# A change to a kernel

A Trainium2 kernel in Tile for eight cores. Each change is traced through the code before it is run; then its result is given, and at the end why.

## The reference

~~~python
import math
import jax, jax.numpy as jnp
from jax import lax
import numpy as np
D_MODEL = 1024
BATCH = 1
SEQ = 512
DEPTH = 2
N_MIXERS = 2
HEAD_DIM = 64
V_DIM = 2 * HEAD_DIM
N_HEADS = D_MODEL // V_DIM
QK_WIDTH = N_HEADS * 2 * HEAD_DIM
V_WIDTH = N_HEADS * V_DIM
ROT_DIM = HEAD_DIM // 4
ROPE_THETA = 500000.0
Q_BLOCK = 128
CONV_WIDTH = 3
CONV_DIM = D_MODEL
D_FF = 4 * D_MODEL
EPS = 1e-6
N_ATTN = (DEPTH + 1) // 2
N_CONV = DEPTH // 2
kernel_name = "hybrid_diffattn_shortconv_sandwich"
def rmsnorm(x, g):
    xf = x.astype(jnp.float32)
    y = xf * lax.rsqrt(jnp.mean(xf * xf, axis=-1, keepdims=True) + EPS)
    return (y * g.astype(jnp.float32)).astype(x.dtype)
def rope_tables(seq_len):
    pos = jnp.arange(seq_len, dtype=jnp.float32)
    inv_freq = ROPE_THETA ** (-jnp.arange(0, ROT_DIM, 2, dtype=jnp.float32) / ROT_DIM)
    ang = pos[:, None] * inv_freq[None, :]
    return jnp.cos(ang), jnp.sin(ang)
def apply_partial_rope(t, cos, sin):
    half = ROT_DIM // 2
    x1 = t[..., :half].astype(jnp.float32)
    x2 = t[..., half:ROT_DIM].astype(jnp.float32)
    c = cos[None, :, None, None, :]
    s = sin[None, :, None, None, :]
    rot = jnp.concatenate([x1 * c - x2 * s, x2 * c + x1 * s], axis=-1).astype(t.dtype)
    return jnp.concatenate([rot, t[..., ROT_DIM:]], axis=-1)
def lambda_init_fn(layer_idx):
    return 0.8 - 0.6 * math.exp(-0.3 * layer_idx)
def diff_attention(x, w_qkv, w_o, lq1, lk1, lq2, lk2, subln_g, lambda_init):
    B, S, _ = x.shape
    qkv = x @ w_qkv
    q = qkv[..., :QK_WIDTH].reshape(B, S, N_HEADS, 2, HEAD_DIM)
    k = qkv[..., QK_WIDTH:2 * QK_WIDTH].reshape(B, S, N_HEADS, 2, HEAD_DIM)
    v = qkv[..., 2 * QK_WIDTH:].reshape(B, S, N_HEADS, V_DIM)
    cos, sin = rope_tables(S)
    q = apply_partial_rope(q, cos, sin) * (HEAD_DIM ** -0.5)
    k = apply_partial_rope(k, cos, sin)
    lam = (jnp.exp(jnp.sum(lq1.astype(jnp.float32) * lk1.astype(jnp.float32)))
           - jnp.exp(jnp.sum(lq2.astype(jnp.float32) * lk2.astype(jnp.float32)))
           + lambda_init)
    n_blocks = S // Q_BLOCK
    qb = q.reshape(B, n_blocks, Q_BLOCK, N_HEADS, 2, HEAD_DIM).transpose(1, 0, 2, 3, 4, 5)
    k32 = k.astype(jnp.float32)
    key_pos = jnp.arange(S)
    def block(args):
        q_i, i = args
        s = jnp.einsum('bqhcd,bkhcd->bhcqk', q_i.astype(jnp.float32), k32)
        q_pos = i * Q_BLOCK + jnp.arange(Q_BLOCK)
        mask = key_pos[None, :] <= q_pos[:, None]
        s = jnp.where(mask, s, -jnp.inf)
        p = jax.nn.softmax(s, axis=-1)
        a = p[:, :, 0] - lam * p[:, :, 1]
        return jnp.einsum('bhqk,bkhe->bqhe', a.astype(v.dtype), v)
    o = lax.map(block, (qb, jnp.arange(n_blocks)))
    o = o.transpose(1, 0, 2, 3, 4).reshape(B, S, N_HEADS, V_DIM)
    o = rmsnorm(o, subln_g) * (1.0 - lambda_init)
    return o.reshape(B, S, V_WIDTH) @ w_o
def short_conv(x, w_in, conv_w, w_out):
    h = x @ w_in
    b_gate = h[..., :CONV_DIM]
    c_gate = h[..., CONV_DIM:2 * CONV_DIM]
    u = c_gate * h[..., 2 * CONV_DIM:]
    up = jnp.pad(u, ((0, 0), (CONV_WIDTH - 1, 0), (0, 0)))
    S = x.shape[1]
    y = (conv_w[0] * up[:, 0:S] + conv_w[1] * up[:, 1:S + 1] + conv_w[2] * up[:, 2:S + 2])
    return (b_gate * y) @ w_out
def sq_relu_mlp(x, w_up, w_down):
    return jnp.square(jax.nn.relu(x @ w_up)) @ w_down
def setup_float32(seed: int = 0) -> dict:
    key = jax.random.key(0)
    ks = jax.random.split(key, 20)
    f32 = jnp.float32
    D = D_MODEL
    def nrm(k, shape, scale):
        return jax.random.normal(k, shape, f32) * scale
    return {
        "x": nrm(ks[0], (BATCH, SEQ, D), 1.0),
        "attn_w_qkv": nrm(ks[1], (N_ATTN, D, 2 * QK_WIDTH + V_WIDTH), D ** -0.5),
        "attn_w_o": nrm(ks[2], (N_ATTN, V_WIDTH, D), V_WIDTH ** -0.5),
        "attn_lambda_q1": nrm(ks[3], (N_ATTN, HEAD_DIM), 0.1),
        "attn_lambda_k1": nrm(ks[4], (N_ATTN, HEAD_DIM), 0.1),
        "attn_lambda_q2": nrm(ks[5], (N_ATTN, HEAD_DIM), 0.1),
        "attn_lambda_k2": nrm(ks[6], (N_ATTN, HEAD_DIM), 0.1),
        "attn_subln_g": 1.0 + nrm(ks[7], (N_ATTN, V_DIM), 0.02),
        "conv_w_in": nrm(ks[8], (N_CONV, D, 3 * CONV_DIM), D ** -0.5),
        "conv_w": nrm(ks[9], (N_CONV, CONV_WIDTH, CONV_DIM), CONV_WIDTH ** -0.5),
        "conv_w_out": nrm(ks[10], (N_CONV, CONV_DIM, D), CONV_DIM ** -0.5),
        "mlp_w_up": nrm(ks[11], (DEPTH, D, D_FF), D ** -0.5),
        "mlp_w_down": nrm(ks[12], (DEPTH, D_FF, D), D_FF ** -0.5),
        "norm_mixer_pre": 1.0 + nrm(ks[13], (DEPTH, D), 0.02),
        "norm_mixer_post": 1.0 + nrm(ks[14], (DEPTH, D), 0.02),
        "norm_mlp_pre": 1.0 + nrm(ks[15], (DEPTH, D), 0.02),
        "norm_mlp_post": 1.0 + nrm(ks[16], (DEPTH, D), 0.02),
    }
def reference_float32(x, attn_w_qkv, attn_w_o, attn_lambda_q1, attn_lambda_k1, attn_lambda_q2,
              attn_lambda_k2, attn_subln_g, conv_w_in, conv_w, conv_w_out, mlp_w_up,
              mlp_w_down, norm_mixer_pre, norm_mixer_post, norm_mlp_pre, norm_mlp_post):
    for i in range(DEPTH):
        h = rmsnorm(x, norm_mixer_pre[i])
        j = i // N_MIXERS
        if i % N_MIXERS == 0:
            m = diff_attention(h, attn_w_qkv[j], attn_w_o[j], attn_lambda_q1[j],
                               attn_lambda_k1[j], attn_lambda_q2[j], attn_lambda_k2[j],
                               attn_subln_g[j], lambda_init_fn(i))
        else:
            m = short_conv(h, conv_w_in[j], conv_w[j], conv_w_out[j])
        x = x + rmsnorm(m, norm_mixer_post[i])
        h = rmsnorm(x, norm_mlp_pre[i])
        x = x + rmsnorm(sq_relu_mlp(h, mlp_w_up[i], mlp_w_down[i]), norm_mlp_post[i])
    return x
_drawn_inputs = setup_float32
def setup_float32(seed=0):
    import zlib
    import numpy as np
    out = dict(_drawn_inputs(seed))
    spreads = {}
    factors = {'attn_lambda_q2': 64.0,
     'attn_subln_g': 7.956,
     'norm_mlp_pre': 2.735,
     'norm_mlp_post': 3.34,
     'norm_mixer_post': 2.91}
    for name, (base, spread) in spreads.items():
        noise = np.random.default_rng([zlib.crc32(name.encode()), seed]).standard_normal(out[name].shape)
        drawn = base * np.exp(spread * noise) if base else spread * noise
        out[name] = __import__('jax').numpy.asarray(drawn.astype(out[name].dtype))
    for name, factor in factors.items():
        out[name] = (out[name] * factor).astype(out[name].dtype)
    return out
def setup_inputs():
    return {k: jnp.asarray(v).astype(jnp.bfloat16) for k, v in setup_float32(0).items()}
def reference(**inputs):
    out = reference_float32(**{k: v.astype(jnp.float32) for k, v in inputs.items()})
    return jax.tree.map(lambda v: v.astype(jnp.bfloat16), out)
~~~

## The kernel

This version passes the check below.

~~~python
import math
import numpy as np
import concourse.bass as bass
from concourse import mybir
D = 1024
SEQ = 512
EPS = 1e-6
LAMBDA_INIT = 0.8 - 0.6 * math.exp(0.0)
ROT = 16
THETA = 500000.0
HEAD_DIM = 64
GROUPS = [list(range(8))]
AF = mybir.ActivationFunctionType
ALU = mybir.AluOpType
BF = mybir.dt.bfloat16
F32 = mybir.dt.float32
AX = mybir.AxisListType
def input_shard_spec():
    every = ("core_a", "core_b", "hbm")
    return {
        "mlp_w_up": (None, None, every),
        "mlp_w_down": (None, every, None),
        "conv_w": (None, None, every),
    }
def _np_bf16():
    import ml_dtypes
    return ml_dtypes.bfloat16
def kernel(tc, ins, outs):
    nc = tc.nc
    out = outs[0]
    ident_np = np.eye(128, dtype=np.float32)
    mask_np = np.where(np.arange(128)[None, :] > np.arange(128)[:, None], -1e30, 0.0)
    sel_np = (np.arange(128)[:, None] % 32 == np.arange(128)[None, :] % 32).astype(np.float32)
    pos = np.arange(SEQ, dtype=np.float32)
    inv = (np.float32(THETA) ** (-np.arange(0, ROT, 2, dtype=np.float32) / ROT)).astype(np.float32)
    ang = (pos[:, None] * inv[None, :]).astype(np.float32)
    cos, sin = np.cos(ang).T, np.sin(ang).T
    ctab, stab = np.ones((128, SEQ), np.float32), np.zeros((128, SEQ), np.float32)
    swap_np = np.zeros((128, 128), np.float32)
    for base in (0, HEAD_DIM):
        ctab[base : base + 8] = ctab[base + 8 : base + 16] = cos
        stab[base : base + 8], stab[base + 8 : base + 16] = -sin, sin
        for e in range(8):
            swap_np[base + e, base + 8 + e] = swap_np[base + 8 + e, base + e] = 1.0
    red_np = np.zeros((128, 2, 32), np.float32)
    for p in range(128):
        for T in range(2):
            red_np[p, T, 16 * T + p % 16] = 1.0
    cb_np = np.concatenate([ident_np, mask_np, swap_np, red_np.reshape(128, 64)], axis=1).astype(_np_bf16())
    ct_np = np.concatenate([ctab, stab], axis=1).astype(_np_bf16())
    cf_np = np.concatenate([sel_np, ident_np], axis=1)
    cb_dram = nc.inline_tensor(cb_np, name="const_bf")
    ct_dram = nc.inline_tensor(ct_np, name="const_rope")
    cf_dram = nc.inline_tensor(cf_np, name="const_f32")
    pid = nc.sync.partition_id()
    ET = mybir.EngineType
    with (
        tc.sbuf_pool(name="w", bufs=1) as wp,
        tc.sbuf_pool(name="work", bufs=2) as sp,
        tc.psum_pool(name="mm", bufs=7) as pmm,
        tc.psum_pool(name="keep", bufs=1) as pkeep,
        tc.manual_schedule(),
    ):
        def const_tile(shape, dt, name):
            return wp.tile(shape, dt, name=name)
        def bank(name, shape=(128, 512), dt=F32):
            return pmm.tile(list(shape), dt, name=name, tag="mm")
        def mm(*args, **kw):
            return nc.tensor.matmul(*args, **kw)
        def follow(d, inst):
            tc.add_manual_dep(
                d.ins, inst.ins.name,
                mybir.DependencyInfo(mybir.DependencyClass.Sync, mybir.DependencyReason.DATA),
                reason="loads keep pace with the work",
            )
        def load(dst, src, after=None):
            d = nc.sync.dma_start(out=dst, in_=src)
            for inst in after or ():
                follow(d, inst)
        mhalf = const_tile([128, 1], F32, "mhalf")
        nc.vector.memset(mhalf[:], -0.5)
        x_rows = ins["x"][0].rearrange("(c s) (q d) -> c q s d", c=2, q=4)
        def load_x(c):
            nc.sync.dma_start(out=xs[c][:], in_=x_rows[c][:, bass.ds(pid * 32, 32)])
        def load_qkv(s, after=None):
            load(
                wqkv[:, :, 128 * s : 128 * s + 128],
                ins["attn_w_qkv"][0].rearrange("(k p) f -> p k f", p=128)[:, :, bass.ds(pid * 128 + 1024 * s, 128)],
                after,
            )
        def load_gain_rows(w, n, eng=nc.sync):
            eng.dma_start(out=grow[w][:], in_=ins[n].rearrange("l (k p) -> (l k) p", p=128))
        xs = [const_tile([128, 256], BF, f"xs{c}") for c in range(2)]
        wqkv = const_tile([128, 8, 384], BF, "wqkv")
        grow = [const_tile([16, 128], BF, f"grow{w}") for w in range(2)]
        cb = const_tile([128, 448], BF, "cb")
        ident, maskb, swap = cb[:, 0:128], cb[:, 128:256], cb[:, 256:384]
        red = cb[:, 384:448].rearrange("p (T m) -> p T m", T=2)
        ct = const_tile([128, 2, SEQ], BF, "ct")
        cf = const_tile([128, 256], F32, "cf")
        sel, identf = cf[:, 0:128], cf[:, 128:256]
        nc.scalar.dma_start(out=cb[:], in_=cb_dram[:, :])
        nc.scalar.dma_start(out=cf[:], in_=cf_dram[:, :])
        load_gain_rows(0, "norm_mixer_pre", nc.scalar)
        warm = const_tile([128, 1], F32, "warm")
        nc.scalar.activation(warm[:], mhalf[:], AF.Exp)
        load_x(0)
        load_qkv(0)
        load_x(1)
        load_qkv(1)
        lamv = const_tile([128, 4, 64], BF, "lamv")
        for i, n in enumerate(("attn_lambda_q1", "attn_lambda_k1", "attn_lambda_q2", "attn_lambda_k2")):
            nc.sync.dma_start(out=lamv[:, i, :], in_=ins[n][0:1, :].broadcast_to([128, 64]))
        subg = const_tile([128, 1], BF, "subg")
        post = {n: const_tile([128, 2, 256], BF, n) for n in ("norm_mixer_post", "norm_mlp_post")}
        wo = const_tile([128, 8, 1024], BF, "wo")
        w_mix = [wo, wo]
        wup = [const_tile([128, 8, 512], BF, f"wup{l}") for l in range(2)]
        wdn = [const_tile([128, 4, 1024], BF, f"wdn{l}") for l in range(2)]
        win = const_tile([128, 8, 384], BF, "win")
        cw = const_tile([128, 3], BF, "cw")
        def post_gains(name):
            src = ins[name][:, :].rearrange("l (q c) -> q l c", q=4)
            for l in range(2):
                yield 0.2, (post[name][:, l, :], src[:, l].unsqueeze(1).broadcast_to([4, 32, 256]))
        def load_rows(t, src):
            n, width = t.shape[1], t.shape[2]
            step = 1024 // width
            for k in range(0, n, step):
                yield 0.78, (t[:, k : k + step], src.rearrange("(k p) f -> p k f", p=128)[:, k : k + step])
        def late_loads():
            rope = ct_dram[:, :].rearrange("p (a b) -> p a b", a=2)
            win_src = ins["conv_w_in"][0].rearrange("(k p) f -> p k f", p=128)
            wdn0 = list(load_rows(wdn[0], ins["mlp_w_down"][0]))
            wup1 = list(load_rows(wup[1], ins["mlp_w_up"][1]))
            wdn1 = list(load_rows(wdn[1], ins["mlp_w_down"][1]))
            wout = list(load_rows(wo, ins["conv_w_out"][0]))
            yield "agx0"
            yield 0.4, (ct[:, :, 0:256], rope[:, :, 0:256])
            yield 0.0, "rope0"
            yield 1.46, (
                wqkv[:, :, 256:384],
                ins["attn_w_qkv"][0].rearrange("(k p) f -> p k f", p=128)[:, :, bass.ds(pid * 128 + 2048, 128)],
            )
            yield 0.0, "v"
            yield "agx1"
            yield 0.4, (ct[:, :, 256:512], rope[:, :, 256:512])
            yield 0.0, "rope1"
            yield 0.08, (subg[:], ins["attn_subln_g"].rearrange("a e -> e a"))
            yield 0.04, (grow[1][:], ins["norm_mlp_pre"].rearrange("l (k p) -> (l k) p", p=128))
            yield 0.0, "gains"
            yield from load_rows(wo, ins["attn_w_o"][0])
            yield from post_gains("norm_mixer_post")
            yield 0.0, "mix0"
            yield "o0"
            yield from load_rows(wup[0], ins["mlp_w_up"][0])
            yield 0.0, "up0"
            yield from wdn0[0:1]
            yield "agm00"
            yield from wdn0[1:4]
            yield 0.0, "down0"
            yield "o1"
            yield from post_gains("norm_mlp_post")
            yield 0.0, "post"
            for s in range(3):
                for h in range(2):
                    yield 0.73, (
                        win[:, 4 * h : 4 * h + 4, 128 * s : 128 * s + 128],
                        win_src[:, 4 * h : 4 * h + 4, bass.ds(pid * 128 + 1024 * s, 128)],
                    )
            yield 0.2, (cw[:], ins["conv_w"][0].rearrange("k p -> p k"))
            yield 0.0, "conv"
            yield "rs0011"
            yield from wout
            yield 0.0, "mix1"
            yield "rb0"
            yield from wup1[0:3]
            yield "agc1"
            yield "y0"
            yield from wup1[3:4]
            yield 0.0, "up1"
            yield from wdn1[0:2]
            yield "rb1"
            yield from wdn1[2:4]
            yield 0.0, "down1"
        ag = [
            [[const_tile([128, 8, 128], BF, f"ag{s}{c}{j}") for j in range(2)] for c in range(2)] for s in range(3)
        ]
        agx = [[const_tile([128, 4, 8, 32], BF, f"agx{c}{j}") for j in range(2)] for c in range(2)]
        rb = [const_tile([128, 8, 32], F32, f"rb{c}") for c in range(2)]
        a2a = [[const_tile([128, 8, 32], BF, f"a2a{s}{c}") for c in range(2)] for s in range(2)]
        rs = [
            [[const_tile([128, 2, 512], BF, f"rs{l}{c}{h}") for h in range(2)] for c in range(2)] for l in range(2)
        ]
        fin = [const_tile([128, 8, 256], BF, f"fin{c}") for c in range(2)]
        shared = [t[:] for grp in (*(a for b in ag for a in b), *agx, rb, *a2a, *(a for b in rs for a in b), fin) for t in grp]
        zeros = const_tile([128, 512], BF, "zeros")
        nc.vector.memset(zeros[:], 0.0)
        keep = pkeep.tile([128, 512], F32, name="keep")
        ones = const_tile([32, 128], F32, "ones")
        nc.vector.memset(ones[:], 1.0)
        u = const_tile([128, 2 + SEQ], BF, "u")
        nc.vector.memset(u[:, 0:2], 0.0)
        gpre = const_tile([128, 2, 2, 8], F32, "gpre")
        lamp = const_tile([128, 2, 64], F32, "lamp")
        lamq = lamv[:].rearrange("p (a b) e -> p a b e", b=2)
        neglam = const_tile([128, 1], F32, "neglam")
        lamdiag = const_tile([128, 128], F32, "lamdiag")
        subg8 = const_tile([128, 1], F32, "subg8")
        cdiag = [const_tile([128, 128], BF, f"cd{k}") for k in range(3)]
        free = {"PE": 0.6, "ACT": 0.0, "DVE": 0.0, "POOL": 0.0, "DMA": 0.0}
        lag = {"PE": 0.2, "ACT": 0.08, "DVE": 0.08, "POOL": 0.08}
        now, end = [0.0], [0.0]
        events = {}
        procs = []
        running = [None]
        def spawn(gen, prio=0.0, wait=0.0, slack=0.0):
            procs.append({"g": gen, "t": max(now[0], end[0]) + wait, "e": None, "p": prio, "s": slack, "n": len(procs)})
        def spend(engine, dur):
            free[engine] = max(free[engine], now[0]) + dur
            end[0] = max(end[0], free[engine] + lag[engine])
        def idle(engine):
            return max(0.0, free[engine] - end[0])
        def then():
            now[0] = end[0]
        def sent(dur):
            free["DMA"] = max(free["DMA"], end[0] + 0.6) + dur
            return free["DMA"] + 0.5
        def mark(name, at=None):
            events[name] = end[0] if at is None else at
        def priority(x, slack=0.0):
            running[0]["p"], running[0]["s"] = x, slack
        def start_of(p):
            t = p["t"] if p["e"] is None else max(p["t"], events.get(p["e"], float("inf")))
            return max(t, free["PE"]) if p["p"] >= 1 else t
        def drive():
            live = list(procs)
            while live:
                p = min(live, key=lambda p: (start_of(p) + p["s"], p["p"], p["n"]))
                at = start_of(p)
                assert at < float("inf"), [p["e"] for p in live]
                while at - free["PE"] > (0.5 if at < 40 else 0.75):
                    mm(keep[:], zeros[:, 0:128], zeros[:], start=True, stop=True)
                    free["PE"] += 0.43 if free["PE"] < 4.5 else 0.27
                known = len(procs)
                now[0] = end[0] = at
                p["e"], running[0] = None, p
                try:
                    r = next(p["g"])
                except StopIteration:
                    live.remove(p)
                else:
                    p["t"] = end[0]
                    if isinstance(r, str):
                        p["t"], p["e"] = now[0], r
                    elif r is not None:
                        p["t"] += r
                live.extend(procs[known:])
        def small(name, n=1):
            return sp.tile([128, n], F32, name=name, bufs=6)
        def power(v, r=None):
            r = small("rstd") if r is None else r
            nc.gpsimd.tensor_tensor(r[:], v, mhalf[:], ALU.pow)
            spend("POOL", 0.51)
            return r
        def square_sum(src, n=256, scale=1.0):
            junk = sp.tile([128, n], BF, name=f"junk{n}", bufs=1 if n > 256 else 2)
            ss = small("ss")
            nc.scalar.activation(junk[:], src, AF.Square, scale=scale, accum_out=ss[:])
            spend("ACT", 0.2 + n * 0.00085)
            return ss
        def same_token(ss):
            ps = bank("pss")
            mm(ps[:, 0:1], sel, ss[:], start=True, stop=True)
            spend("PE", 0.14)
            return ps[:, 0:1]
        def prescale(a, name):
            a2 = const_tile([128, 1], F32, name + "q")
            nc.vector.tensor_scalar(a2[:], a[:], a[:], 1.0 / D, ALU.mult, ALU.mult)
            spend("DVE", 0.13)
            return a, a2
        def cores(ap):
            return ap.rearrange("p (R t) -> p R t", R=8)
        def gathered(slots, q, j):
            return slots[j][:].rearrange("p R (q r) -> p q R r", q=4)[:, q]
        def every(c, q, j):
            return agx[c][j][:, q].rearrange("p R r -> p (R r)")
        KK = [(q, j) for j in range(2) for q in range(4)]
        def transpose_gains(w):
            gp = bank("pg", (128, 512), BF)
            nc.tensor.transpose(gp[:, 0:16], grow[w][:], ident[0:16, 0:16])
            spend("PE", 0.1)
            yield
            nc.vector.tensor_copy(gpre[:, w].rearrange("p b c -> p (b c)"), gp[:, 0:16])
            spend("DVE", 0.1)
        def prepare():
            yield 3.0
            yield from transpose_gains(0)
            mark("gpre")
            yield max(0.0, 7.3 - now[0])
            nc.gpsimd.tensor_tensor(lamp[:], lamq[:, :, 0, :], lamq[:, :, 1, :], ALU.mult)
            lams = const_tile([128, 2], F32, "lams")
            nc.vector.tensor_reduce(lams[:], lamp[:], AX.X, ALU.add)
            spend("POOL", 0.3)
            then()
            spend("DVE", 0.2)
            yield
            lame = const_tile([128, 2], F32, "lame")
            nc.scalar.activation(lame[:], lams[:], AF.Exp)
            spend("ACT", 0.1)
            yield
            nc.vector.scalar_tensor_tensor(
                neglam[:], lame[:, 1:2], -LAMBDA_INIT, lame[:, 0:1], ALU.add, ALU.subtract
            )
            spend("DVE", 0.1)
            yield
            nc.vector.tensor_scalar(lamdiag[:], identf, neglam[:], None, ALU.mult)
            spend("DVE", 0.17)
            mark("lambda")
            yield "loaded gains"
            nc.vector.tensor_scalar(subg8[:], subg[:], 1.0 - LAMBDA_INIT, None, ALU.mult)
            spend("DVE", 0.1)
            mark("subg")
            yield from transpose_gains(1)
        gate = {}
        def launched(name, inst):
            gate[name] = inst
            mark("sent " + name)
        def loader():
            after, done = [], 0.0
            for item in late_loads():
                if isinstance(item, str):
                    yield "sent " + item
                    after.append(gate[item])
                    free["DMA"] = max(free["DMA"], now[0] + 1.3)
                elif isinstance(item[1], str):
                    mark("loaded " + item[1], done + 0.95)
                else:
                    load(*item[1], after)
                    after = []
                    free["DMA"] += item[0]
                    done = free["DMA"]
        def prepare_conv():
            yield "agm01"
            yield "loaded conv"
            cwf = const_tile([128, 3], F32, "cwf")
            nc.vector.tensor_copy(cwf[:], cw[:])
            for k in range(3):
                nc.vector.tensor_scalar(cdiag[k][:], ident, cwf[:, k : k + 1], None, ALU.mult)
            spend("DVE", 0.6)
        def prepare_x(c, at):
            yield at
            ss = square_sum(xs[c][:])
            yield
            ps = same_token(ss)
            yield
            v = small("var")
            nc.vector.tensor_scalar(v[:], ps, 1.0 / D, EPS, ALU.mult, ALU.add)
            spend("DVE", 0.07)
            yield
            r = power(v[:])
            yield
            xn = sp.tile([128, 256], BF, name="xb")
            nc.vector.tensor_scalar(xn[:], xs[c][:], r[:], None, ALU.mult)
            spend("DVE", 0.2)
            yield
            yield "gpre"
            yield from send_rows(xn, 0, 0, agx[c], f"agx{c}")
        qkT = const_tile([128, 2, SEQ], BF, "qkT")
        qT, kT = qkT[:, 0, :], qkT[:, 1, :]
        vs = [const_tile([128, 2, 128], BF, f"v{c}") for c in range(2)]
        o_send = [const_tile([128, 8, 32], BF, f"osend{c}") for c in range(2)]
        y_send = [const_tile([128, 8, 32], BF, f"ysend{c}") for c in range(2)]
        def qkv(c):
            tok = slice(256 * c, 256 * c + 256)
            yield f"agx{c}"
            if c == 1:
                yield "rope01"
            qk = sp.tile([128, 512], BF, name="qk")
            def evacuate(s, ps):
                cols = slice(256 * s, 256 * s + 256)
                nc.scalar.activation(qk[:, cols], ps[:, 0:256], AF.Copy, scale=HEAD_DIM ** -0.5 if s == 0 else 1.0)
                spend("ACT", 0.27)
                mark(f"qk{c}{s}")
                yield
                yield f"loaded rope{c}"
                if c == 1:
                    yield "dg1"
                pr = bank("pr")
                mm(pr[:, 0:256], swap, qk[:, cols], start=True, stop=True)
                t1 = sp.tile([128, 256], BF, name="t1")
                t2 = sp.tile([128, 256], BF, name="t2")
                nc.vector.tensor_tensor(t1[:], qk[:, cols], ct[:, 0, tok], ALU.mult)
                spend("PE", 0.13)
                spend("DVE", 0.2)
                yield
                nc.vector.tensor_tensor(t2[:], pr[:, 0:256], ct[:, 1, tok], ALU.mult)
                spend("DVE", 0.34)
                yield
                nc.vector.tensor_tensor(qkT[:, s, tok], t1[:], t2[:], ALU.add)
                spend("DVE", 0.2)
                mark(f"rope{c}{s}")
            for s in range(2):
                ps = bank("pqk")
                yield max(0.0, 6.0 + 1.5 * s - now[0])
                for n, (q, j) in enumerate(KK):
                    mm(
                        ps[:, 0:256], wqkv[:, 2 * q + j, 128 * s : 128 * s + 128], every(c, q, j),
                        start=n == 0, stop=n == 7,
                    )
                    if n % 2 == 1:
                        spend("PE", 0.263)
                        if n < 7:
                            yield -0.2
                spawn(evacuate(s, ps))
                yield -0.2
        def values(c):
            yield f"qk{c}1"
            yield "loaded v"
            yield max(0.0, 10.0 - now[0])
            pv = bank("pv")
            for T in range(2):
                for n, (q, j) in enumerate(KK):
                    mm(
                        pv[:, 128 * T : 128 * T + 128],
                        every(c, q, j)[:, 128 * T : 128 * T + 128], wqkv[:, 2 * q + j, 256:384],
                        start=n == 0, stop=n == 7,
                    )
                    if n % 4 == 3:
                        spend("PE", 0.263)
                        yield -0.2
            yield 0.2
            if c == 0:
                nc.scalar.activation(vs[c][:].rearrange("p a b -> p (a b)"), pv[:, 0:256], AF.Copy)
                spend("ACT", 0.26)
            else:
                nc.vector.tensor_copy(vs[c][:].rearrange("p a b -> p (a b)"), pv[:, 0:256])
                spend("DVE", 0.34)
            mark(f"v{c}")
        def attend(i):
            n = 128 * (i + 1)
            yield f"rope{i // 2}0"
            yield f"rope{i // 2}1"
            if i >= 2:
                yield "pt0"
                yield "pt1"
            s, nm = (sp.tile([128, 2], F32, name=x, bufs=4) for x in ("s", "nm"))
            sc = [bank("sc0"), bank("sc1")]
            for c in range(2):
                lo = 64 * c
                mm(
                    sc[c][:, 0:n], qT[lo : lo + 64, 128 * i : 128 * i + 128], kT[lo : lo + 64, 0:n],
                    start=True, stop=False, skip_group_check=True,
                )
            for c in range(2):
                mm(sc[c][:, 128 * i : n], ident, maskb, start=False, stop=True, skip_group_check=True)
            spend("PE", 0.12 + n * 0.0014)
            yield
            for c in range(2):
                if i >= 2:
                    yield idle("DVE")
                nc.vector.tensor_reduce(nm[:, c : c + 1], sc[c][:, 0:n], AX.X, ALU.max, negate=True)
                spend("DVE", 0.07 + n * 0.00104)
            yield
            p = sp.tile([128, 2, 512], BF, name="p")
            for c in range(2):
                if i >= 2:
                    yield idle("ACT")
                nc.scalar.activation(
                    p[:, c, 0:n], sc[c][:, 0:n], AF.Exp, bias=nm[:, c : c + 1], scale=1.0,
                    accum_out=s[:, c : c + 1],
                )
                spend("ACT", 0.24 + n * 0.00083)
            yield "lambda"
            yield
            dg = sp.tile([128, 128], BF, name="dg")
            if i == 3:
                yield "mix00 scaled"
            if i == 2:
                yield "sent agm00"
            r2 = small("r2")
            nc.vector.reciprocal(r2[:], s[:, 1:2])
            nc.vector.tensor_scalar(dg[:], lamdiag[:], s[:, 0:1], r2[:], ALU.mult, ALU.mult)
            po = bank("po")
            nc.vector.tensor_scalar(po[:, 128:129], s[:, 0:1], math.sqrt(128 * EPS), None, ALU.mult)
            spend("DVE", 0.45)
            mark(f"dg{i}")
            yield
            at = bank("at")
            for j in range(i + 1):
                blk = slice(128 * j, 128 * j + 128)
                mm(at[:, blk], p[:, 0, blk], ident, start=True, stop=False, skip_group_check=True)
                mm(at[:, blk], p[:, 1, blk], dg[:], start=False, stop=True, skip_group_check=True)
            spend("PE", 0.13 * (i + 1))
            yield
            if i >= 2:
                yield idle("ACT")
            ab = sp.tile([128, 512], BF, name="ab")
            nc.scalar.activation(ab[:, 0:n], at[:, 0:n], AF.Copy)
            spend("ACT", 0.05 + n * 0.00083)
            yield
            yield f"v{i // 2}"
            for j in range(i + 1):
                mm(
                    po[:, 0:128], ab[:, 128 * j : 128 * j + 128], vs[j // 2][:, j % 2, :], start=j == 0, stop=j == i
                )
            spend("PE", 0.07 * (i + 1))
            yield
            ss = square_sum(po[:, 0:129], 129, 128 ** -0.5)
            mark(f"ss{i}")
            yield
            f = power(ss[:])
            yield
            on = sp.tile([128, 128], BF, name="on")
            nc.scalar.activation(on[:], po[:, 0:128], AF.Copy, scale=f[:])
            spend("ACT", 0.26)
            yield
            pt = bank("pt", (128, 512), BF)
            nc.tensor.transpose(pt[:, 0:128], on[:], ident)
            spend("PE", 0.07)
            mark(f"pt{i}")
            yield
            yield "subg"
            o_made[i // 2] = nc.vector.tensor_scalar(
                o_send[i // 2][:, 4 * (i % 2) : 4 * (i % 2) + 4, :], pt[:, 0:128].rearrange("p (S t) -> p S t", S=4),
                subg8[:], None, ALU.mult,
            )
            spend("DVE", 0.2)
            mark(f"att{i}")
        o_made = [None] * 4
        resid, pre_b = [xs[0][:], xs[1][:]], [None, None]
        with tc.collective(replica_groups=GROUPS, shared_outs=shared, sems=40) as cc:
            sems = iter(cc.sems)
            def send_rows(xb, which, l, slots, name):
                ps = bank("psend", (128, 2, 4, 32), BF)
                for j in range(2):
                    nc.tensor.transpose(
                        ps[:, j].rearrange("p q r -> p (q r)"), xb[:, 128 * j : 128 * j + 128], ident
                    )
                spend("PE", 0.13)
                yield
                for j in range(2):
                    ht = sp.tile([128, 4, 32], BF, name=f"ht{j}")
                    g = gpre[:, which, l].rearrange("p (q j) -> p q j", j=2)[:, :, j]
                    last = nc.vector.tensor_tensor(
                        ht[:], ps[:, j], g.unsqueeze(2).broadcast_to([128, 4, 32]), ALU.mult
                    )
                    sm = next(sems)
                    if len(slots[j].shape) == 4:
                        inc = cc.remote_dma_broadcast_einops(
                            slots[j][:], ht[:], remote_sem=sm, repeat="R p q r -> S p q R r"
                        )
                    else:
                        inc = cc.remote_dma_broadcast_einops(
                            slots[j][:], ht[:].rearrange("p a b -> p (a b)"), remote_sem=sm, repeat="R p f -> S p R f"
                        )
                    cc.wait_inc(sm, inc, acquire=[slots[j][:]])
                    spend("DVE", 0.2)
                    sent(0.73)
                mark(name, free["DMA"] - 0.1)
                launched(name, last)
            def a2a_send(s, c, src, name, inst):
                sm = next(sems)
                inc = cc.remote_dma_broadcast_einops(
                    a2a[s][c][:], src[:], remote_sem=sm, rearrange="R p S f -> S p R f"
                )
                cc.wait_inc(sm, inc, acquire=[a2a[s][c][:]])
                mark(name, sent(0.19))
                launched(name, inst)
            def send_scale(col, slot, name):
                dia = sp.tile([32, 32], F32, name="bl")
                nc.vector.tensor_scalar(dia[:], identf[0:32, 0:32], col, None, ALU.mult)
                spend("DVE", 0.1)
                yield
                ps = bank("pscale")
                mm(ps[:, 0:32], ones[:], dia[:], start=True, stop=True)
                spend("PE", 0.14)
                yield
                row = sp.tile([128, 32], F32, name="brow")
                inst = nc.vector.tensor_copy(row[:], ps[:, 0:32])
                spend("DVE", 0.1)
                yield
                sm = next(sems)
                inc = cc.remote_dma_broadcast_einops(slot[:], row[:], remote_sem=sm, repeat="R p f -> S p R f")
                cc.wait_inc(sm, inc, acquire=[slot[:]])
                mark(name, sent(0.37))
                launched(name, inst)
            def residual(m, g, c, pre, res, name=""):
                ss = square_sum(m)
                yield
                ps = same_token(ss)
                mg = sp.tile([128, 256], F32, name="mg")
                if pre is None:
                    nc.vector.tensor_tensor(mg[:], m, g, ALU.mult)
                else:
                    nc.vector.scalar_tensor_tensor(mg[:], m, pre[0][:], g, ALU.mult, ALU.mult)
                spend("DVE", 0.37)
                yield
                v = small("var")
                nc.vector.tensor_scalar(v[:], ps, 1.0 / D if pre is None else pre[1][:], EPS, ALU.mult, ALU.add)
                spend("DVE", 0.13)
                mark(name + " scaled")
                yield
                f = power(v[:])
                yield
                xb = sp.tile([128, 256], BF, name="xb")
                nc.vector.scalar_tensor_tensor(xb[:], mg[:], f[:], resid[c], ALU.mult, ALU.add)
                spend("DVE", 0.4)
                res.extend([xb, mg, f])
                yield
            def after(l, c, kind, mg, f, old):
                x1 = const_tile([128, 256], F32, f"x{kind}{l}{c}")
                nc.vector.scalar_tensor_tensor(x1[:], mg[:], f[:], old, ALU.mult, ALU.add)
                spend("DVE", 0.4)
                resid[c] = x1[:]
                yield
                ss = square_sum(x1[:])
                yield
                ps = same_token(ss)
                yield
                if (kind, c) == ("mlp", 1):
                    yield "mix10 scaled"
                v = small("var")
                nc.vector.tensor_scalar(v[:], ps, 1.0 / D, EPS, ALU.mult, ALU.add)
                iv = const_tile([128, 1], F32, f"iv{kind}{l}{c}")
                nc.vector.reciprocal(iv[:], v[:])
                spend("DVE", 0.2)
                if kind == "mix":
                    pre_b[c] = prescale(iv, f"iv{kind}{l}{c}")
                else:
                    yield
                    r = power(v[:], const_tile([128, 1], F32, f"rc{c}"))
                    yield from send_scale(iv[0:32], rb[c], f"rb{c}")
                    pre_b[c] = prescale(r, f"rc{c}")
            def mix_out(l, c):
                yield f"loaded mix{l}"
                w = w_mix[l]
                ps = bank("pmix")
                for r in range(8):
                    for q in range(4):
                        mm(
                            ps[32 * q : 32 * q + 32, 0:256], a2a[l][c][:, r, :], w[:, r, 256 * q : 256 * q + 256],
                            start=r == 0, stop=r == 7, tile_position=(0, 32 * q), skip_group_check=True,
                        )
                spend("PE", 1.16)
                if (l, c) == (0, 1):
                    mark("wo free")
                yield
                res = []
                yield from residual(ps[:, 0:256], post["norm_mixer_post"][:, l], c, None if l == 0 else pre_b[c], res, f"mix{l}{c}")
                yield from send_rows(res[0], 1, l, ag[2 * l][c], f"agm{l}{c}")
                spawn(after(l, c, "mix", res[1], res[2], resid[c]), 0.5, 5.0)
            def mlp(l, c):
                yield f"loaded up{l}"
                src = ag[2 * l][c]
                act = sp.tile([128, 4, 256], BF, name="act")
                def square(h, ps):
                    rl = sp.tile([128, 512], F32, name="rl")
                    nc.scalar.activation(rl[:], ps[:], AF.Relu)
                    spend("ACT", 0.48)
                    yield
                    for m in range(2):
                        nc.vector.tensor_tensor(
                            act[:, 2 * h + m, :].rearrange("p (T S t) -> p S T t", T=2, S=8),
                            ps[:, 256 * m : 256 * m + 256].rearrange("p (S T t) -> p S T t", T=2, S=8),
                            rl[:, 256 * m : 256 * m + 256].rearrange("p (S T t) -> p S T t", T=2, S=8), ALU.mult,
                        )
                    spend("DVE", 0.7)
                    mark(f"act{l}{c}{h}")
                for h in range(2):
                    ps = bank("pup")
                    for m in range(2):
                        for n, (q, j) in enumerate(KK):
                            mm(
                                cores(ps[:, 256 * m : 256 * m + 256]),
                                wup[l][:, 2 * q + j, 256 * h + 128 * m : 256 * h + 128 * m + 128],
                                gathered(src, q, j), start=n == 0, stop=n == 7,
                            )
                            if n == 3:
                                spend("PE", 0.525)
                                yield -0.2
                        spend("PE", 0.525)
                        if m == 0:
                            yield -0.2
                    spawn(square(h, ps))
                    yield -0.2
                part = sp.tile([128, 2, 1024], BF, name="part")
                tiles_apart = c == 1
                pd = {}
                for h, T in ((0, 0), (0, 1), (1, 0), (1, 1)):
                    n = 256 if tiles_apart and (h, T) == (1, 1) else 512
                    pd[h, T] = [(bank(f"pd{h}{T}"), 512 * h + lo, n) for lo in range(0, 512, n)]
                def evacuate(h, T):
                    for k, (ps, lo, n) in enumerate(pd[h, T]):
                        dst = part[:, T, lo : lo + n]
                        if (h, T, k) != (1, 1, 0):
                            inst = nc.scalar.activation(dst, ps[:, 0:n], AF.Copy)
                            spend("ACT", 0.05 + n * 0.00084)
                        else:
                            inst = nc.vector.tensor_copy(dst, ps[:, 0:n])
                            spend("DVE", 0.07 + n * 0.00104)
                    mark(f"part{l}{c}{h}{T}")
                    if T == 0 and not tiles_apart:
                        return
                    yield
                    if not tiles_apart:
                        yield f"part{l}{c}{h}0"
                    sm = next(sems)
                    if tiles_apart:
                        dst = rs[l][c][h][:, T]
                        inc = cc.remote_dma_broadcast_einops(
                            dst, part[:, T, 512 * h : 512 * h + 512], remote_sem=sm,
                            rearrange="R (S t) c -> S (R t) c", sizes={"S": 8},
                        )
                    else:
                        dst = rs[l][c][h][:]
                        inc = cc.remote_dma_broadcast_einops(
                            dst, part[:, :, 512 * h : 512 * h + 512], remote_sem=sm,
                            rearrange="R (S t) T c -> S (R t) T c", sizes={"S": 8},
                        )
                    cc.wait_inc(sm, inc, acquire=[dst])
                    arrival = sent(0.37 if tiles_apart else 0.73)
                    if not tiles_apart:
                        mark(f"rs{l}{c}{h}0", arrival)
                    mark(f"rs{l}{c}{h}{T}", arrival)
                    launched(f"rs{l}{c}{h}{T}", inst)
                for half in range(2):
                    yield f"act{l}{c}{half}"
                    yield f"loaded down{l}"
                    for h in range(2):
                        for T in range(2):
                            for ps, lo, n in pd[h, T]:
                                for m in (2 * half, 2 * half + 1):
                                    mm(
                                        ps[:, 0:n], act[:, m, 128 * T : 128 * T + 128],
                                        wdn[l][:, m, lo : lo + n], start=m == 0, stop=m == 3,
                                    )
                            spend("PE", 0.53)
                            if half == 1:
                                spawn(evacuate(h, T), -1.0)
                                if (h, T) == (1, 1):
                                    priority(0.0)
                                    mark(f"dense{l}{c}")
                            yield -0.2
            def mlp_sum(l, c, res):
                yield "loaded post"
                ps = bank("psum")
                for h in range(2):
                    for T in range(2):
                        yield f"rs{l}{c}{h}{T}" if (h, T) == (1, 1) else f"rs{l}{c}10"
                        for q in (2 * h, 2 * h + 1):
                            mm(
                                ps[32 * q : 32 * q + 32, 0:256], red[:, T, :],
                                rs[l][c][h][:, T, 256 * (q % 2) : 256 * (q % 2) + 256],
                                start=T == 0, stop=T == 1, tile_position=(0, 32 * q), skip_group_check=True,
                            )
                        spend("PE", 0.19)
                yield
                yield from residual(ps[:, 0:256], post["norm_mlp_post"][:, l], c, pre_b[c], res)
            def conv(c):
                yield "loaded conv"
                ps = [bank("pc0"), bank("pc1")]
                dst = {1: ps[0][:, 0:256], 2: ps[0][:, 256:512], 0: ps[1][:, 0:256]}
                bg = sp.tile([128, 256], F32, name="bg")
                def gate_u():
                    yield f"rb{c}"
                    cg = sp.tile([128, 256], F32, name="cg")
                    nc.vector.tensor_tensor(cores(cg[:]), cores(dst[1]), rb[c][:], ALU.mult)
                    spend("DVE", 0.34)
                    yield
                    nc.vector.tensor_tensor(u[:, 2 + 256 * c : 258 + 256 * c], dst[2], cg[:], ALU.mult)
                    spend("DVE", 0.34)
                    mark(f"conv{c}")
                def gate_b():
                    yield
                    nc.scalar.activation(bg[:], dst[0], AF.Copy)
                    spend("ACT", 0.26)
                for s in (1, 2, 0):
                    for n, (q, j) in enumerate(KK):
                        mm(
                            cores(dst[s]), win[:, 2 * q + j, 128 * s : 128 * s + 128], gathered(ag[1][c], q, j),
                            start=n == 0, stop=n == 7,
                        )
                        if n % 2 == 1:
                            spend("PE", 0.263)
                            if (s, n) == (2, 7):
                                spawn(gate_u(), -0.5)
                            if (s, n) == (0, 7):
                                spawn(gate_b(), -0.5)
                            yield -0.2
                priority(0.0)
                yield f"conv{c}"
                taps = bank("taps")
                for k in range(3):
                    mm(taps[:, 0:256], cdiag[k][:], u[:, 256 * c + k : 256 * c + k + 256], start=k == 0, stop=k == 2)
                spend("PE", 0.4)
                yield
                inst = nc.vector.tensor_tensor(
                    y_send[c][:].rearrange("p S t -> p (S t)"), taps[:, 0:256], bg[:], ALU.mult
                )
                spend("DVE", 0.34)
                a2a_send(1, c, y_send[c], f"y{c}", inst)
                yield f"y{c}"
            def finish(c, xb):
                dst = out[0, 256 * c : 256 * c + 256].rearrange("(R t) (q c) -> q t R c", R=8, q=4)
                parts = 1 + 3 * c
                for h in range(parts):
                    half = slice(128 // parts * h, 128 // parts * (h + 1))
                    sm = next(sems)
                    inc = cc.remote_dma_broadcast_einops(
                        fin[c][half], xb[half, :], remote_sem=sm, repeat="R p f -> S p R f"
                    )
                    cc.wait_inc(sm, inc, acquire=[fin[c][half]])
                if c == 0:
                    yield "sent rs1111"
                for q in range(4):
                    eng = nc.sync if q % 2 == 0 or c == 0 else nc.scalar
                    d = eng.dma_start(out=dst[q], in_=fin[c][32 * q : 32 * q + 32])
                    if (c, q) == (0, 0):
                        follow(d, gate["rs1111"])
            def chunk(c):
                yield f"att{2 * c}"
                yield f"att{2 * c + 1}"
                a2a_send(0, c, o_send[c], f"o{c}", o_made[c])
                yield f"o{c}"
                yield from mix_out(0, c)
                heavy = 1.0 + 0.1 * c
                priority(heavy)
                yield f"agm0{c}"
                yield from mlp(0, c)
                res = []
                yield from mlp_sum(0, c, res)
                yield from send_rows(res[0], 0, 1, ag[1][c], f"agc{c}")
                spawn(after(0, c, "mlp", res[1], res[2], resid[c]), 0.5)
                if c == 1:
                    yield "conv0"
                priority(heavy + 0.5, 0.3)
                yield f"agc{c}"
                yield from conv(c)
                yield from mix_out(1, c)
                if c == 1:
                    yield "dense10"
                priority(heavy + 1, 0.3 if c == 0 else 0.0)
                yield f"agm1{c}"
                yield from mlp(1, c)
                res = []
                yield from mlp_sum(1, c, res)
                yield from finish(c, res[0])
            spawn(prepare())
            for c, at in enumerate((3.5, 5.4)):
                spawn(prepare_x(c, at), 0.01 * c)
            spawn(prepare_conv(), 0.6)
            spawn(loader())
            for c in range(2):
                spawn(qkv(c), 1.0 + 0.1 * c)
                spawn(values(c), 1.01 + 0.1 * c)
                for i in (2 * c, 2 * c + 1):
                    spawn(attend(i), 0.1 * (i ^ 1))
            for c in range(2):
                spawn(chunk(c), 0.05 * c)
            drive()
~~~

## The check

Each version is built for the chip and then run in the instruction-level simulator with its race detector on. The run must end, and the outputs must be finite and agree with the reference within bounds. A version can fail by a data race, a semaphore race, a deadlock, NaN or inf, wrong values, a read of memory that it has not written, or a refusal by the build. The simulator fills memory that was never written with NaN and refuses most reads of bytes that still belong to an earlier tile. Tile gives a tile its slot at its first write; tiles of one tag take their slots in the order in which the code first writes them, while other ready work may be reordered; a deadlock over slots is found when the kernel is built. The race detector takes semaphore waits and drains, with what follows from them, as order. Queue order serves between TensorE's matmuls and transposes, except in the row-tile case below; on another engine it does not order a compute instruction's write after an earlier compute instruction's read, whatever the distance. It also counts as data races, when nothing orders them, two engines on one PSUM bank and 32-partition quadrant, reads included; two matmuls from different row tiles of one tiling mode into one bank and quadrant; and two Pool instructions in which different Q7 cores both read or both write the same 16 partitions, the cores being counted from each operand's start partition. A wait on an engine's compute instruction covers its earlier compute instructions. Most reads of SBUF or PSUM bytes last written under another tensor's name are refused, padding included.

## Change 1, to the kernel above

~~~diff
--- before.py
+++ after.py
@@ -556,8 +556,11 @@
                         )
                     cc.wait_inc(sm, inc, acquire=[slots[j][:]])
                     spend("DVE", 0.2)
-                    sent(0.73)
+                    arrival = sent(0.73)
+                    if j == 0:
+                        mark(name + " half", arrival - 0.15)
                 mark(name, free["DMA"] - 0.1)
+                mark(name + " all", arrival - 0.15)
                 launched(name, last)
             def a2a_send(s, c, src, name, inst):
                 sm = next(sems)
@@ -652,7 +655,7 @@
                 spawn(after(l, c, "mix", res[1], res[2], resid[c]), 0.5, 5.0)
             def mlp(l, c):
                 yield f"loaded up{l}"
-                src = ag[2 * l][c]
+                src, got = ag[2 * l][c], f"agm{l}{c}"
                 act = sp.tile([128, 4, 256], BF, name="act")
                 def square(h, ps):
                     rl = sp.tile([128, 512], F32, name="rl")
@@ -669,18 +672,19 @@
                     mark(f"act{l}{c}{h}")
                 for h in range(2):
                     ps = bank("pup")
-                    for m in range(2):
-                        for n, (q, j) in enumerate(KK):
+                    order = [(m, j) for j in range(2) for m in range(2)]
+                    for step, (m, j) in enumerate(order if h == 0 else sorted(order)):
+                        if h == 0 and j == 1:
+                            yield f"{got} all"
+                        for q in range(4):
                             mm(
                                 cores(ps[:, 256 * m : 256 * m + 256]),
                                 wup[l][:, 2 * q + j, 256 * h + 128 * m : 256 * h + 128 * m + 128],
-                                gathered(src, q, j), start=n == 0, stop=n == 7,
+                                gathered(src, q, j), start=(q, j) == (0, 0), stop=(q, j) == (3, 1),
+                                skip_group_check=True,
                             )
-                            if n == 3:
-                                spend("PE", 0.525)
-                                yield -0.2
                         spend("PE", 0.525)
-                        if m == 0:
+                        if step < 3:
                             yield -0.2
                     spawn(square(h, ps))
                     yield -0.2
@@ -826,7 +830,7 @@
                 yield from mix_out(0, c)
                 heavy = 1.0 + 0.1 * c
                 priority(heavy)
-                yield f"agm0{c}"
+                yield f"agm0{c} half"
                 yield from mlp(0, c)
                 res = []
                 yield from mlp_sum(0, c, res)
@@ -841,7 +845,7 @@
                 if c == 1:
                     yield "dense10"
                 priority(heavy + 1, 0.3 if c == 0 else 0.0)
-                yield f"agm1{c}"
+                yield f"agm1{c} half"
                 yield from mlp(1, c)
                 res = []
                 yield from mlp_sum(1, c, res)
~~~

### Trace

1. Hunks in order.
 - `send_rows`: the return of `sent(0.73)` is kept as `arrival`. New event names `name + " half"` (at j == 0) and `name + " all"` are marked. The semaphores, `ht` tiles and `slots` tiles are unchanged.
 - `mlp` head: adds the Python string `got = f"agm{l}{c}"`.
 - `mlp` up-projection: the loop over `m` and `KK` becomes four steps of (m, j), each with four matmuls over q. It touches the PSUM tile `pup` (tag `mm`, one bank of 512 fp32), `wup[l]` and `ag[2*l][c][j]`. It adds `skip_group_check=True` and new `start`/`stop` expressions. A wait on `"{got} all"` is added for h == 0, j == 1.
 - `chunk`, twice: the event waited for before `mlp` becomes `agm0{c} half`, then `agm1{c} half`.

2. Event names. `mark` only writes the Python dict `events`, and `yield "name"` only steers `drive()`. `chunk` runs `yield from mix_out(l, c)` to its end, which includes `send_rows(res[0], 1, l, ag[2 * l][c], f"agm{l}{c}")`. So `agm00 half` and `agm00 all` both exist before `chunk` asks for them. The plain name `agm01`, used by `prepare_conv`, is still marked by `mark(name, free["DMA"] - 0.1)`. `launched(name, last)` still serves `"sent agm00"`. With a free DMA value F after j = 1, `arrival` is F + 0.5, so `all` is F + 0.35 and finite. The assertion `at < float("inf")` is not endangered by these names.

3. Do matmuls placed earlier read `ag` before it arrives? The j = 0 matmuls read `gathered(src, q, 0)`, that is `slots[0]`, a separate tile from `slots[1]`. Each tile has its own `sm = next(sems)` and its own `cc.wait_inc(sm, inc, acquire=[slots[j][:]])`, both written before any matmul of `mlp`. The real dependency is the acquire on the tile. An estimate in `events` that is too early costs PE waiting time, not correctness. Closed by `acquire=[slots[j][:]]`.

4. Could the PE queue wait for a remote half that itself needs later PE work? Both broadcasts for j = 0 and j = 1 are written in the same `send_rows` before the first up matmul. Their PE inputs, the two transposes into `psend`, precede them. All cores run the same order. The PE instruction that waits for `ag[..][1]` therefore waits for sends whose producers are earlier in the code on every core. No cycle follows from the data.

5. Slots of tag `mm`, 7 buffers. `pup` is one bank as before, first written by its first matmul. In h == 0 it may now be held across the wait for `all`, during which other generators can take banks. The old loop also yielded within the accumulation at n == 3 and after m == 0, so it too was held across other work. The exact interleaving follows from the estimated times over the whole schedule and is not formed here. The printed lines show no cycle, but this stays a small residual risk.

6. Indices and operand legality. For h == 0, `order = [(m, j) for j in range(2) for m in range(2)]` is (0,0), (1,0), (0,1), (1,1). For h == 1, `sorted(order)` is (0,0), (0,1), (1,0), (1,1). The `wup` slice `2 * q + j` runs over 0, 2, 4, 6 and then 1, 3, 5, 7, so all eight K blocks are covered once per m. Each output is 128 partitions by 256 fp32, which is 1 KiB, and the two m halves together fill 2 KiB: one bank. Shapes and engines are unchanged and legal.

7. Accumulation flags for h == 1. Step 0 (m = 0, j = 0): q = 0 has `start=(q, j) == (0, 0)` true, and q = 1..3 add. Step 1 (m = 0, j = 1): four more add, and the last has `stop`. Step 2 (m = 1, j = 0): q = 0 starts columns 256:512. The m = 0 group is already complete, and clearing bits leaves its data alone. Steps 2 and 3 finish m = 1. The second half is right.

8. Accumulation flags for h == 0, same bank.
 - Step 0 (m = 0, j = 0): q = 0 starts columns 0:256; q = 1, 2, 3 add. Columns 0:256 hold the sum over K blocks 0, 2, 4, 6, with their bits set. The group is not finished.
 - Step 1 (m = 1, j = 0): q = 0 again has `start` true, now with output `ps[:, 256:512]` in the same bank and on the same 128 partitions.
 
 Question: does this start touch columns 0:256? The Trainium skill's PSUM page says that a first matmul of a group clears the written bits over the whole 2 KiB bank for the quadrants it writes, whichever bytes it names, and leaves the data. All four quadrants are written here. The bits of columns 0:256 become clear while their partial sum is still there.

9. Continuing h == 0.
 - Step 2 (m = 0, j = 1): q = 0 has start false and targets columns 0:256, whose bits are clear. The same page states that such a matmul overwrites where the bit is clear. The partial over blocks 0, 2, 4, 6 is lost, and the element becomes the product for block 1 alone. The bits are then set, so q = 1, 2, 3 add blocks 3, 5, 7.
 - Step 3 (m = 1, j = 1): the bits of columns 256:512 have been set since step 1 and no start has come since, so they add correctly.
 
 Final state: m = 1 is complete; m = 0 holds only the j = 1 half of its contraction.

10. Does anything rescue this? `wup` and `src` offer no re-accumulation, no memset of `ps` precedes the group, and `square(h, ps)` reads the bank only after all steps. Steps 0 and 1 are separated from step 2 by PE program order, and other generators write other banks. Nothing can swap the second start to before the first group, as the order is the code order on one queue. The old loop closed m = 0 with eight matmuls before m = 1 started, so it did not meet this. `skip_group_check=True` is passed on these matmuls, as on other interleaved groups such as `mix_out`. There the groups lie in different quadrants (`ps[32 * q : 32 * q + 32, ...]`), so their clears do not meet. Here the groups share all quadrants.

11. Size of the error. Per core, `act[:, 0, :]` is wrong: 128 of the 512 hidden units, so a quarter of the hidden layer. It is wrong in both layers and both chunks, on all eight cores. Each wrong unit is the squared relu of a half sum, a finite number but far from the full one. The down-projection mixes these into every output column, and the post norm, with gain about 3.34, adds the result to the residual. The error is of the order of the MLP output itself, not rounding. Overwritten PSUM was written by the PE, so no NaN arises and no unwritten byte is read.

12. Races. The reads of `ps` by ScalarE and VectorE in `square` are unchanged and follow the last matmul through tracked dependencies. The matmuls have K = 128, so no row tiles enter. Semaphore counts are unchanged, since one `next(sems)` per broadcast remains.

13. Weighing. The lost half sum in h == 0, m == 0 happens on every schedule and every core. The only other doubt is bank pressure in tag `mm`, which is merely possible and has no shown cycle. The forecast is a run that ends cleanly with finite but wrong outputs, because the second start in one bank clears the open group's bits.

Verdict before the run: it gives wrong values (chance of passing: 4 in 100).

### Result

The version gave wrong values.

~~~text
AssertionError: relative error 4.224060e-01 > 2e-2
assert 0.4224059596053727 < 0.02
~~~

## Trying a fix

Steps 8 and 9 found it: for h == 0 the start of m = 1 clears the bits of m = 0's open sum, giving the relative error 0.4224 against 0.02. Both halves need one start before either begins, so one zero product over all 512 columns opens the bank.

~~~diff
--- before.py
+++ after.py
@@ -673,4 +673,6 @@
                 for h in range(2):
                     ps = bank("pup")
+                    if h == 0:
+                        mm(ps[:], zeros[:, 0:128], zeros[:], start=True, stop=False, skip_group_check=True)
                     order = [(m, j) for j in range(2) for m in range(2)]
                     for step, (m, j) in enumerate(order if h == 0 else sorted(order)):
@@ -681,5 +683,5 @@
                                 cores(ps[:, 256 * m : 256 * m + 256]),
                                 wup[l][:, 2 * q + j, 256 * h + 128 * m : 256 * h + 128 * m + 128],
-                                gathered(src, q, j), start=(q, j) == (0, 0), stop=(q, j) == (3, 1),
+                                gathered(src, q, j), start=h == 1 and (q, j) == (0, 0), stop=(q, j) == (3, 1),
                                 skip_group_check=True,
                             )
~~~

The zero product writes all 512 columns and sets their bits. The 16 later matmuls of h == 0 then only add, and h == 1 keeps its closed groups. No tile, event, send or spend changes, so the interleaving that ran to the comparison stays. The bank is taken at the same place in the code. Another wrong value hidden behind the first is the main remaining risk, and it looks small. Chance of passing: 94 in 100.

The patched version passed the check.

The run confirms that the sums of h == 0 now survive; the patched version was not run on a chip. The patch cures the fault and keeps the early j = 0 matmuls and both waits. "Both halves need one start before either begins" goes too far: a start on the first real matmul alone would also serve. The patch adds four matmuls per core, one in each call of `mlp`, which no `spend` counts. No other place needs mending.

## Why change 1 failed

The deciding rule is from the Trainium skill's PSUM page: a start clears the written bits of the whole bank in the quadrants it writes, and a later matmul overwrites where a bit is clear. Before the change each m finished its eight matmuls before the next start in that bank, so no open sum could lose its bits. By the same page a chip would give the same wrong sums, without an error; not run there.

The trace in hindsight. Steps 8 and 9 decided it, and the finite wrong result agrees with steps 10 and 11. Step 11's size of the error was an estimate that the run bore out. Step 5 left the slot pressure of `mm` open, resting on an interleaving it did not form. The failing version was built and ran, and the patched version keeps the same steps, waits and estimates, so no slot deadlock showed in either. The pass also settles the early reads of step 3 and the waiting cycle of step 4 for the simulator.

To carry over. When a change interleaves two accumulation groups over different columns of one PSUM bank and the same quadrants, check that no matmul there carries the start flag while another group has a partial sum still to be added to, and that each group's first matmul finds its written bits clear, carries the start flag itself, or adds onto zeros.
